# A change to a kernel

A Trainium2 kernel in raw Bass. Each change is traced through the code before it is run; then its result is given, and at the end why.

## The inputs

From the reference program:

~~~python
D_MODEL = 1024
BATCH = 1
SEQ = 512
DEPTH = 1
HEAD_DIM = 64
MIX_WIDTH = D_MODEL
ATTN_WIDTH = MIX_WIDTH // 2
ATTN_Q_HEADS = ATTN_WIDTH // HEAD_DIM
ATTN_KV_HEADS = 2
KV_WIDTH = ATTN_KV_HEADS * HEAD_DIM
WINDOW = 128
ATTN_BLOCK = 128
RWKV_WIDTH = MIX_WIDTH // 4
RWKV_HEADS = RWKV_WIDTH // HEAD_DIM
DECAY_LORA = 64
ICLR_LORA = 64
RWKV_LN_EPS = 64e-5
GLA_VAL_WIDTH = MIX_WIDTH // 4
GLA_HEADS = 4
GLA_VAL_DIM = GLA_VAL_WIDTH // GLA_HEADS
GLA_KEY_WIDTH = GLA_VAL_WIDTH // 2
GLA_KEY_DIM = GLA_KEY_WIDTH // GLA_HEADS
GLA_GATE_LORA = 16
GLA_GATE_NORMALIZER = 16.0
GLA_CHUNK = 64
IN_SPLITS = (ATTN_WIDTH, KV_WIDTH, KV_WIDTH, ATTN_WIDTH,
             3 * RWKV_WIDTH, RWKV_WIDTH,
             GLA_KEY_WIDTH, GLA_KEY_WIDTH, GLA_VAL_WIDTH, GLA_VAL_WIDTH)
IN_WIDTH = 2 * ATTN_WIDTH + 2 * KV_WIDTH + 4 * RWKV_WIDTH + 2 * GLA_KEY_WIDTH + 2 * GLA_VAL_WIDTH
NORM_EPS = 1e-6
DEPTH_2 = 2
N_META = 16
BLOCK_Q = 128
ROPE_THETA = 10000.0
RMS_EPS = 1e-6
def setup_inputs(seed=0):
    out = dict(first_inputs(seed))
    for name, value in second_inputs(seed + 1).items():
        if name != "x":
            out[name + "_2"] = value
    return out
def setup_inputs(seed=0):
    import zlib
    import numpy as np
    out = dict(_drawn_inputs(seed))
    spreads = {}
    factors = {'attn_sinks': 4.357,
     'rwkv_mu_w': 8.0,
     'rwkv_a0': 4.001,
     'rwkv_k_k': 5.165,
     'rwkv_k_a': 2.887,
     'rwkv_ln_w': 3.394,
     'rwkv_ln_b': 4.687,
     'gla_gk_b': 3.448,
     'gla_norm_w': 3.373,
     'da_lambda_q1_2': 8.0,
     'da_subln_2': 3.265,
     'dsa_norm_2': 4.327,
     'dsa_idx_k_norm_2': 5.623,
     'ffn_norm_2': 2.877,
     'ffn_conv_b_2': 2.923}
    for name, (base, spread) in spreads.items():
        noise = np.random.default_rng([zlib.crc32(name.encode()), seed]).standard_normal(out[name].shape)
        drawn = base * np.exp(spread * noise) if base else spread * noise
        out[name] = __import__('jax').numpy.asarray(drawn.astype(out[name].dtype))
    for name, factor in factors.items():
        out[name] = (out[name] * factor).astype(out[name].dtype)
    return out
~~~

## The kernel

This version passes the check below. Parts that the changes do not touch are left out, as marked.

~~~python
import math
from contextlib import ExitStack
import numpy as np
from concourse import mybir
P = 128
D = 1024
KT = D // P
T1 = 512
META = 16
T2 = T1 + META
HALF = T2 // 2
FFN = 2816
FT = FFN // P
RING = 8
RAW = 4
SPLIT = 2
# ... lines 17 to 33 left out
N_OUT = 8
N_DA = 24
N_DSA = 31
N_UP = 2 * FT
N_DOWN = 3 * KT
S_IN1 = N_ADA
S_OUT1 = S_IN1 + N_IN1
S_DA = S_OUT1 + N_OUT
S_DAO = S_DA + N_DA
S_UP0 = S_DAO + N_OUT
S_DOWN0 = S_UP0 + N_UP
S_DSA = S_DOWN0 + N_DOWN
S_DSAO = S_DSA + N_DSA
S_UP1 = S_DSAO + N_OUT
S_DOWN1 = S_UP1 + N_UP
N_SLOTS = S_DOWN1 + N_DOWN
def build(nc, ins, out_t):
# ... lines 51 to 57 left out
    def sb(name, shape, dt=F32):
        return ctx.enter_context(nc.sbuf_tensor(name, shape, dt))
    def sem(name):
        return ctx.enter_context(nc.semaphore(name))
    class Steps:
        def __init__(self, eng, counter):
            self.eng, self.counter, self.n = eng, counter, 0
        def did(self, ins):
            ins.then_inc(self.counter, 1)
            self.n += 1
            return ins
        def settle(self):
            self.eng.wait_ge(self.counter, self.n)
        def link(self, ins):
            self.did(ins)
            self.settle()
    psum = ctx.enter_context(nc.psum_tensor("banks", [P, 8, 512], F32))
# ... lines 75 to 77 left out
    ones = sb("ones", [P, P])
    identb = sb("identb", [P, P], BF16)
    causalb = sb("causalb", [P, P], BF16)
    rs = sb("rs", [P, T2])
    ada = sb("ada", [P, 24])
    small = sb("small", [P, 64])
    stat = sb("stat", [P, 4, 8])
    stat2 = sb("stat2", [P, 8])
# ... lines 86 to 110 left out
    def col(name, i=0, n=1):
        a = COL[name][0] + i
        return cols[:, a:a + n]
# ... lines 114 to 191 left out
    ARENA2 = 29376
    raw = sb("raw", [P, RAW, KT * P])
    w_hi = sb("w_hi", [P, SPLIT, KT * P], F32R)
    w_lo = sb("w_lo", [P, SPLIT, KT * P], F32R)
    hn_hi = sb("hn_hi", [P, KT, T2], F32R)
    hn_lo = sb("hn_lo", [P, KT, T2], F32R)
    sq = sb("sq", [P, 2, T2])
# ... lines 199 to 201 left out
    cosT = cb.take(T2)
    sinT = cb.take(T2)
    kz = cb.take(8, T2)
    rope_buf = cb.take(2, 4, T2)
    oT = rope_buf.rearrange("p a b t -> p (a b) t")
    vch = cb.take(2, T2)
    wch = vch[:, 0, :]
# ... lines 209 to 213 left out
    assert cb.at <= ARENA2 - 8 * 2 * T2 - 5 * 1024
    cb.at = ARENA2 - 8 * 2 * T2 - 5 * 1024
    vtok = cb.take(5, 1024)
# ... lines 217 to 222 stand in the diff
    a_lo = third.enter_context(nc.sbuf_tensor("a_lo", [P, FT, T2], F32R))
    u_in = third.enter_context(nc.sbuf_tensor("u_in", [P, 4, T2 + 2], F32))
    u_c = third.enter_context(nc.sbuf_tensor("u_c", [P, 4, T2], F32))
    third.close()
    def rope_t(i, j):
        return rope_buf[:, i % 2, j, :]
    def prob(u, c, maps=2):
        return prob_buf[:, u % 4, c, :] if maps == 2 else prob_flat[:, u % 4, :]
    def prob1(j):
        return prob_flat[:, j, :]
    w_loaded = [sem(f"w_loaded{r}") for r in range(RING)]
    raw_loaded = [sem(f"raw_loaded{r}") for r in range(RAW)]
    names = """slot_used params_in x_in consts_in meta_in out_stored dve_step act_step pool_step
# ... lines 236 to 238 left out
        g_absz g_ln g_cum g_diff g_exp g_lvl g_score g_taken g_zero g_tr g_trc g_qk g_sc g_sd g_ops g_ost g_osq g_osum g_ovar g_ostd g_done
        r_zero r_kkraw r_kksq r_kksum r_kkstd r_decay r_exps r_ready r_bon r_bonsum r_prod r_masked r_tokps r_toksb
# ... lines 241 to 248 stand in the diff
    block = ctx.enter_context(nc.Block())
    def bank(b, n=T1):
        return psum[:, b, 0:n]
    def pair(g, parts=P):
        return psum[0:parts, 2 * (g % 3):2 * (g % 3) + 2, 0:HALF]
    def halves(v):
        return v.rearrange("p (a b) -> p a b", a=2)
# ... lines 256 to 264 left out
    def y1(g):
        return y1_buf[:, g, :]
# ... lines 267 to 269 left out
    EPS = 1e-6
# ... lines 271 to 284 left out
        return banks_of(2 * (n % 3) + c if n < 4 else 2 + 2 * c, n)
    def sc_sb(v, n):
# ... lines 287 to 296 stand in the diff
                t = slice(a * HALF, (a + 1) * HALF)
                o = psum[:, 2 * (g % 3) + a, 0:HALF]
                mm(o, w[0][:, j, :], x[0][:, k, t], start=first, stop=False)
# ... lines 300 to 321 stand in the diff
            pe.wait_ge(S["v_ch"], base + j + 1)
            if j >= 1:
                pe.wait_ge(S["v_tok"], base + j)
# ... lines 325 to 327 left out
            last.then_inc(S["v_tr"], 1)
        def attention(maps, heads, base_u, base_sc):
# ... lines 330 to 369 left out
            def values(u):
                hd, n, w = units[u]
                pe.wait_ge(S["a_pt"], base_u + u + 1)
                if u >= 1:
                    pe.wait_ge(S["a_o"], base_u + u)
                e = (hd * maps // 2) * P
                for j in range(n + 1):
                    kj = TILES[j][1]
                    last = mm(psum[:, 7, 0:w], vtok[0:kj, j, e:e + P], pt[0:kj, u % 2, j * w:(j + 1) * w], start=j == 0, stop=j == n)
                last.then_inc(S["a_pv"], 1)
# ... lines 380 to 388 left out
        def residual(s0, base, first_free):
            for g in range(KT):
                w = slot(s0 + g)
                if g >= 3:
                    pe.wait_ge(S["res_done"], base + g - 2)
                else:
                    first_free(g)
# ... lines 396 to 406 stand in the diff
                if g >= 3:
                    pe.wait_ge(S["res_done"], base + g - 2)
                else:
                    pe.wait_ge(S["u_evac"], N_UP * (i + 1))
                for part in range(3):
                    w = slot(n)
                    for k in range(8 * part, min(8 * part + 8, FT)):
                        if g == 0:
                            pe.wait_ge(S["a_ready"], FT * i + k + 1)
# ... lines 416 to 426 stand in the diff
                pe.wait_ge(S["v_ch"], g - 16 + 1)
        def da_after(g):
# ... lines 429 to 436 left out
        for hd in range(8):
            pe.wait_ge(S["hd_sq"], hd + 1)
            if hd >= 3:
                pe.wait_ge(S["hd_var"], hd - 2)
            for a in range(2):
                last = mm(psum[:, 2 * (hd % 3) + a, 0:HALF], ones[:, :], prob(hd, 1)[:, a * HALF:(a + 1) * HALF], start=True, stop=True)
            last.then_inc(S["hd_sum"], 1)
# ... lines 444 to 453 stand in the diff
                pe.wait_ge(S["ki_normed"], 1)
            elif g == 6:
                pe.wait_ge(S["wi_ch"], 1)
# ... lines 457 to 475 left out
        for i, (n, hd) in enumerate([(n, hd) for n in range(1, 5) for hd in range(8)]):
# ... lines 477 to 482 left out
            else:
                for a in range(2):
                    last = mm(psum[0:16, 2 * (i % 3) + a, 0:HALF], q, ki2[:, a * HALF:(a + 1) * HALF], start=True, stop=True)
# ... lines 486 to 492 stand in the diff
                v_transpose(g - 24, 8)
        project(S_DSA, range(7, N_DSA), 4, dsa_free2, dsa_after)
        v_transpose(7, 8)
        for b in range(2):
            pe.wait_ge(scattered[b], 128 * 9)
        pe.wait_ge(S["v_tok"], 16)
        attention(1, 16, 40, 80)
# ... lines 500 to 590 stand in the diff
                m = 4 * p + r
# ... lines 592 to 604 stand in the diff
                hd, n, w = units[u]
                act.wait_ge(S["a_max"], base_u + u + 1)
# ... lines 607 to 613 left out
            def copy_pt(u):
# ... lines 615 to 620 left out
                else:
                    A(pt[:, u % 2, 0:64], psum[:, 6, 0:64], ACT.Copy)
                    A(pt[0:16, u % 2, 64:80], psum[0:16, 6, 64:80], ACT.Copy).then_inc(S["a_pt"], 1)
            def out(u):
                hd, n, w = units[u]
                act.wait_ge(S["a_pv"], base_u + u + 1)
                r = slice(0, P) if maps == 2 else slice(64 * (hd % 2), 64 * (hd % 2) + 64)
# ... lines 628 to 634 stand in the diff
                if u + LA_ACT < len(units):
                    exps(u + LA_ACT)
                copy_pt(u)
# ... lines 638 to 691 stand in the diff
            A(prob(hd, 1), oT[:, hd, :], ACT.Square).then_inc(S["hd_sq"], 1)
            if hd:
                act.wait_ge(S["hd_var"], hd)
                A(prob(hd - 1, 0), prob(hd - 1, 0), ACT.Sqrt).then_inc(S["hd_std"], 1)
            if hd >= 2:
                head_high(hd - 2)
        act.wait_ge(S["hd_var"], 8)
# ... lines 699 to 713 stand in the diff
        ahead(S_DSA + 4)
        ahead(S_DSA + 5)
# ... lines 716 to 723 stand in the diff
        for i, (n, hd) in enumerate([(n, hd) for n in range(1, 5) for hd in range(8)]):
# ... lines 725 to 727 left out
            A(sc_sb(prob1(i % 2), n), idx_bank(i, n), ACT.Relu, scale=0.125).then_inc(S["i_relu"], 1)
        act.wait_ge(S["qz_zero"], 3)
        for i in range(10, 18):
            ahead(S_DSA + 7 + 2 * (i - 10))
            if i > 10:
# ... lines 733 to 765 stand in the diff
            a, b = pair(g), pair(g + 1)
            V.tensor_tensor(halves(rope_t(i, 0)), a, cos2, ALU.mult)
# ... lines 768 to 781 stand in the diff
                hd, n, w = units[u]
# ... lines 783 to 796 left out
            def normalise(u):
# ... lines 798 to 802 left out
                if maps == 2:
                    st.did(V.tensor_scalar(s[:, 7:8], s[:, 7:8], nlam[0:w], None, ALU.mult))
                    st.link(V.tensor_scalar(p0, p0, s[:, 6:7], None, ALU.mult))
                    V.scalar_tensor_tensor(out=p0, in0=prob(u, 1)[0:w, 0:keys(n)], scalar=s[:, 7:8], in1=p0, op0=ALU.mult, op1=ALU.add).then_inc(S["a_prob"], 1)
# ... lines 807 to 810 left out
            for u in range(len(units)):
# ... lines 812 to 828 stand in the diff
                st.link(V.tensor_scalar(c, u[:, 2:T2 + 2], w[2], col("conv_b", n), ALU.mult, ALU.add))
                st.link(V.scalar_tensor_tensor(out=c, in0=u[:, 1:T2 + 1], scalar=w[1], in1=c, op0=ALU.mult, op1=ALU.add))
                V.scalar_tensor_tensor(out=c, in0=u[:, 0:T2], scalar=w[0], in1=c, op0=ALU.mult, op1=ALU.add).then_inc(S["conv_done"], 1)
                if g % 2:
# ... lines 833 to 850 stand in the diff
            V.tensor_scalar(halves(prob(hd, 0)), pair(hd), 1.0 / P, EPS, ALU.mult, ALU.add).then_inc(S["hd_var"], 1)
            ve.wait_ge(S["hd_std"], hd + 1)
# ... lines 853 to 867 stand in the diff
        ve.wait_ge(scattered[0], 128 * 5)
        for j in range(2):
            V.scalar_tensor_tensor(out=halves(rope_t(1, 2 + j)), in0=pair(4 + j), scalar=col("idx_norm", j), in1=halves(rope_t(1, 0)),
# ... lines 871 to 887 left out
        for i, (n, hd) in enumerate([(n, hd) for n in range(1, 5) for hd in range(8)]):
# ... lines 889 to 901 left out
        def take_eight(r):
# ... lines 903 to 905 left out
            st.link(V.match_replace(out=s, in_to_replace=top8[0:w, :], in_values=s, imm_value=SELECTED))
# ... lines 907 to 920 stand in the diff
    @block.sync
    def _(sp):
        sp.dma_start(cond, ins["cond"]).then_inc(S["c_in"], 16)
        sp.dma_start(cols[:, :], ins["columns"]).then_inc(S["params_in"], 16)
        for r in range(RING):
            sp.dma_start(ring[:, r, :], ins["weights"][r]).then_inc(w_loaded[r], 16)
# ... lines 927 to 946 left out
        for n in range(S_IN1 + 10, S_DA):
            refill(n)
            j = n - S_IN1 - 16
            if 0 <= j < N_GATE:
                if j:
                    sp.wait_ge(S["gate_used"], j)
                sp.dma_start(gate_w, ins["gate_w"][j]).then_inc(S["gate_in"], 16)
# ... lines 954 to 966 stand in the diff
            sp.dma_start(out_t[:, k:k + 2, :], h[:, k:k + 2, META:T2]).then_inc(S["out_stored"], 16)
        sp.wait_ge(S["out_stored"], 16 * (KT // 2))
    @block.tensor
    def _(pe):
        mm = nc.tensor.matmul
# ... lines 972 to 1055 left out
        for lv in range(8):
            if lv < 7:
                pe.wait_ge(S["g_lvl"], lv + 1)
            if lv == 0:
# ... lines 1060 to 1072 stand in the diff
            last.then_inc(S["g_tr"], 1)
        pe.wait_ge(S["g_qk"], 1)
# ... lines 1075 to 1176 left out
        st = Steps(pool, S["pool_step"])
# ... lines 1178 to 1187 left out
    def _(act):
        A = nc.scalar.activation
        st = Steps(act, S["act_step"])
# ... lines 1191 to 1225 left out
        evac(gz, 12, ACT.Identity, bias=col("gk_b")).then_inc(done, 1)
        take(13)
        evac(gq, 13, scale=32.0 ** -0.5).then_inc(done, 1)
# ... lines 1229 to 1298 left out
        for i in range(2):
# ... lines 1300 to 1317 left out
            for c in range(8):
# ... lines 1319 to 1324 left out
                A(sg[:, i, c * 64:(c + 1) * 64], psum[:, 4 + c % 2, 0:64], ACT.Copy).then_inc(S["r_ysb"], 1)
            act.wait_ge(S["r_cent"], i + 1)
            A(r_e[:, 0, :], sg[:, i, :], ACT.Square).then_inc(S["r_ysq"], 1)
            act.wait_ge(S["r_yvar"], i + 1)
            A(r_e[:, 1, :], r_e[:, 1, :], ACT.Sqrt).then_inc(S["r_ystd"], 1)
        for g in range(N_OUT):
# ... lines 1331 to 1336 stand in the diff
    @block.vector
    def _(ve):
        V = nc.vector
        st = Steps(ve, S["dve_step"])
        V.memset(ones[:, :], 1.0).then_inc(S["zero_cols"], 1)
# ... lines 1342 to 1351 left out
        V.tensor_scalar(rs[:, 0:T1], bank(1), 1.0 / D, 1e-6, ALU.mult, ALU.add).then_inc(S["norm_var"], 1)
# ... lines 1353 to 1360 left out
        st.link(V.scalar_tensor_tensor(out=small[:, 8:16], in0=ada[:, 8:16], scalar=1.0, in1=col("norm_pre", 0, 8), op0=ALU.add, op1=ALU.mult))
# ... lines 1362 to 1366 left out
            V.tensor_scalar(h1[:, k, 1:T1 + 1], h1[:, k, 1:T1 + 1], ada[:, k:k + 1], None, ALU.add).then_inc(S["hn_ready"], 1)
# ... lines 1368 to 1380 left out
        V.scalar_tensor_tensor(out=norm_tmp[:, 0:T1], in0=gz, scalar=-1.0, in1=gz, op0=ALU.mult, op1=ALU.min).then_inc(S["g_absz"], 1)
# ... lines 1382 to 1395 left out
        st.link(V.scalar_tensor_tensor(out=gz, in0=gz, scalar=0.0, in1=norm_tmp[:, 0:T1], op0=ALU.min, op1=ALU.subtract))
# ... lines 1397 to 1488 left out
        for i in range(2):
# ... lines 1490 to 1557 left out
            V.scalar_tensor_tensor(out=sg[:, i, :], in0=bank(0), scalar=-1.0 / 64, in1=sg[:, i, :], op0=ALU.mult, op1=ALU.add).then_inc(S["r_cent"], 1)
            ve.wait_ge(S["r_ysum"], i + 1)
            V.tensor_scalar(r_e[:, 1, :], bank(1), 1.0 / 64, 64e-5, ALU.mult, ALU.add).then_inc(S["r_yvar"], 1)
            ve.wait_ge(S["r_ystd"], i + 1)
            st.link(V.reciprocal(r_e[:, 1, :], r_e[:, 1, :]))
# ... lines 1563 to 1577 stand in the diff
    k, m = w.shape
# ... lines 1579 to 1593 left out
def _layout(a):
# ... lines 1595 to 1597 left out
    cut = np.cumsum([512, 128, 128, 512, 768, 256, 128, 128, 256, 256])
# ... lines 1599 to 1625 left out
    weights = np.concatenate(streams, axis=0)
# ... lines 1627 to 1636 left out
    parts = {
# ... lines 1638 to 1659 left out
def _constants():
# ... lines 1661 to 1682 left out
    return {
# ... lines 1684 to 1688 left out
        "cosT": np.tile(np.cos(ang).T, (4, 1)).astype(f32), "sinT": np.tile(np.sin(ang).T, (4, 1)).astype(f32),
    }
def kernel(**inputs):
# ... lines 1692 to 1695 left out
    ins = {k[3:]: nc.dram_tensor(k, v.shape, mybir.dt.from_np(v.dtype), kind="ExternalInput").ap() for k, v in arrays.items()}
# ... lines 1697 to 1701 left out
~~~

## The check

Each version is built for the chip and then run in the instruction-level simulator with its race detector on. The run must end, and the outputs must be finite and agree with the reference within bounds. A version can fail by a data race, a semaphore race, a deadlock, NaN or inf, wrong values, a read of memory that it has not written, or a refusal by the build. The simulator fills memory that was never written with NaN and refuses most reads of bytes that still belong to an earlier tile.

## Change 1, to the kernel above

~~~diff
--- before.py
+++ after.py
@@ -217,6 +217,12 @@
     qz = cb.take(8, 2, T2)
     qiz = vtok.rearrange("p a b -> p (a b)")[:, 0:8 * T2].rearrange("p (a b t) -> p a b t", a=4, b=2)
     second.close()
+    heads_out = ExitStack()
+    heads_out.enter_context(nc.sbuf_tensor("ahead_of_o_lo", [P, 2 * T2], F32))
+    o_lo = heads_out.enter_context(nc.sbuf_tensor("o_lo", [P, KT, T2], F32R))
+    heads_out.enter_context(nc.sbuf_tensor("ahead_of_o_hi", [P, ARENA2 - 8 * 2 * T2 - 10 * T2], F32))
+    o_hi = heads_out.enter_context(nc.sbuf_tensor("o_hi", [P, KT, T2], F32R))
+    heads_out.close()
     third = ExitStack()
     third.enter_context(nc.sbuf_tensor("tables_again", [P, 2 * T2], F32))
     a_hi = third.enter_context(nc.sbuf_tensor("a_hi", [P, FT, T2], F32R))
@@ -241,8 +247,8 @@
         r_nready r_tps r_tsb r_xps r_wps r_t1sb r_wsb r_ups r_usb r_sps r_ssb r_yps r_ysb
         r_mean r_cent r_ysq r_ysum r_yvar r_ystd r_done x_upd x1_done
             rope_in qz_zero lam_prod lam_sum lam_exp rope_read rope_done v_ch v_tr v_tok a_sc a_max a_exp a_prob a_tr a_pt a_pv a_o
-            hd_sq hd_sum hd_var hd_std hd_done res_done u_zero u_evac conv_done silu_done a_ready
-            w_hi_done w_split sq_used normed x_hi o_hi o_split prod_done a_hi_done final_done
+            hd_sq hd_sum hd_var hd_std hd_done res_done u_evac conv_done silu_done a_ready
+            w_hi_done w_split_d w_split_p sq_used x_hi o_hi o_split prod_done a_hi_done final_done
             ki_sq ki_sum ki_var ki_std ki_normed ki_done wi_ch wi_tr i_sc i_relu i_acc""".split()
     scattered = [sem(f"scattered{i}") for i in range(2)]
     S = {n: sem(n) for n in names}
@@ -287,10 +293,22 @@
         return v[:, 0:keys(n)] if n < 4 else halves(v[0:16, :])
     def hn_base(v):
         return KT * (v - 1)
+    POOL_SLOTS = range(S_DSA + 7, S_DSAO + 2)
+    def split_of(n):
+        if n in POOL_SLOTS:
+            return S["w_split_p"], n - POOL_SLOTS.start + 1
+        earlier = n - S_DA + 1
+        return S["w_split_d"], earlier if n < POOL_SLOTS.start else earlier - len(POOL_SLOTS)
+    def square_sum(v):
+        return prob1(0) if v == 2 else u_c[:, 0, :]
+    def square(v, k):
+        if k == 0:
+            return square_sum(v)
+        return prob1(1 + k % 2) if v == 2 else sq[:, k % 2, :]
     def tensor_block2(pe):
         mm = nc.tensor.matmul
         def slot(n):
-            pe.wait_ge(S["w_split"], n - S_DA + 1)
+            pe.wait_ge(*split_of(n))
             return [w[:, (n - S_DA) % SPLIT, :].rearrange("p (k m) -> p k m", k=KT) for w in (w_hi, w_lo)]
         def both(g, w, x, j, k, first, last):
             for a in range(2):
@@ -300,22 +318,22 @@
                 mm(o, w[0][:, j, :], x[1][:, k, t], start=False, stop=False)
                 ins_ = mm(o, w[1][:, j, :], x[0][:, k, t], start=False, stop=last)
             return ins_
-        def sums(v):
-            for k in range(KT):
-                pe.wait_ge(S["norm_sq"], KT * v + k + 1)
-                for a in range(2):
-                    last = mm(psum[:, 6 + a, 0:HALF], ones[:, :], sq[:, k % 2, a * HALF:(a + 1) * HALF], start=k == 0, stop=k == KT - 1)
-                last.then_inc(S["sq_used"], 1)
+        def norm_sum(v):
+            pe.wait_ge(S["sq_used"], (KT - 1) * (v - 1))
+            for a in range(2):
+                last = mm(psum[:, 6 + a, 0:HALF], ones[:, :], square_sum(v)[:, a * HALF:(a + 1) * HALF], start=True, stop=True)
+            last.then_inc(S["norm_sum"], 1)
         def project(s0, groups, v, free, after=None):
             for g in groups:
                 w = slot(s0 + g)
-                if g >= 3:
-                    free(g - 3)
+                free(g)
                 for k in range(KT):
                     if g == 0:
                         pe.wait_ge(S["hn_ready"], hn_base(v) + k + 1)
                     last = both(g, w, (hn_hi, hn_lo), k, k, k == 0, k == KT - 1)
                 last.then_inc(S["slot_used"], 1)
+                if g == 0:
+                    norm_sum(v)
                 if after:
                     after(g)
         def v_transpose(j, base):
@@ -396,11 +414,16 @@
                 for k in range(KT):
                     if g == 0:
                         pe.wait_ge(S["o_split"], base // 2 + k + 1)
-                    last = both(g, w, (hn_hi, hn_lo), k, k, k == 0, k == KT - 1)
+                    last = both(g, w, (o_hi, o_lo), k, k, k == 0, k == KT - 1)
                 last.then_inc(S["slot_used"], 1)
+        def residual_read(g, base):
+            pe.wait_ge(S["res_done"], base + (7, 8, 6)[g])
         def ffn(i, v, s_up, s_down, base):
             def free(g):
-                pe.wait_ge(S["u_evac"], N_UP * i + g + 1)
+                if g < 3:
+                    residual_read(g, base - 8)
+                else:
+                    pe.wait_ge(S["u_evac"], N_UP * i + g - 2)
             project(s_up, range(N_UP), v, free)
             n = s_down
             for g in range(KT):
@@ -416,11 +439,13 @@
                         last = both(g, w, (a_hi, a_lo), k % 8, k, k == 0, k == FT - 1)
                     last.then_inc(S["slot_used"], 1)
                     n += 1
-        sums(2)
         pe.wait_ge(S["lam_prod"], 1)
         mm(psum[:, 0, 0:2], ones[:, :], stat2[:, 0:2], start=True, stop=True).then_inc(S["lam_sum"], 1)
         pe.wait_ge(S["lam_exp"], 1)
         def da_free(g):
+            g -= 3
+            if g < 0:
+                return
             if g < 16:
                 pe.wait_ge(S["rope_read"], g // 2 + 1)
             else:
@@ -444,10 +469,12 @@
         def da_o_free(g):
             pe.wait_ge(S["hd_var"], 8)
         residual(S_DAO, 0, da_o_free)
-        sums(3)
         ffn(0, 3, S_UP0, S_DOWN0, 8)
-        sums(4)
         def dsa_free(g):
+            if g < 3:
+                residual_read(g, 8)
+                return
+            g -= 3
             if g < 4:
                 pe.wait_ge(S["rope_read"], 8 + g // 2 + 1)
             elif g < 6:
@@ -486,7 +513,7 @@
             last.then_inc(S["i_sc"], 1)
         pe.wait_ge(S["i_relu"], 32)
         def dsa_free2(g):
-            if g >= 7:
+            if g >= 10:
                 dsa_free(g)
         def dsa_after(g):
             if g > 23:
@@ -500,91 +527,59 @@
         def dsa_o_free(g):
             pe.wait_ge(S["a_max"], 120)
         residual(S_DSAO, 16, dsa_o_free)
-        sums(5)
         ffn(1, 5, S_UP1, S_DOWN1, 24)
-        sums(6)
+        norm_sum(6)
     def pool_block2(pool):
         g = nc.gpsimd
         def weight_rest(n):
             pool.wait_ge(S["w_hi_done"], n - S_DA + 1)
             w = (n - S_DA) % SPLIT
-            g.tensor_tensor(w_lo[:, w, :], raw[:, (n - S_DA) % RAW, :], w_hi[:, w, :].bitcast(F32), ALU.subtract).then_inc(S["w_split"], 1)
+            g.tensor_tensor(w_lo[:, w, :], raw[:, (n - S_DA) % RAW, :], w_hi[:, w, :].bitcast(F32), ALU.subtract).then_inc(S["w_split_p"], 1)
         def output_rests(base):
             for k in range(KT):
                 pool.wait_ge(S["o_hi"], base + k + 1)
-                g.tensor_tensor(hn_lo[:, k, :], oT[:, k, :], hn_hi[:, k, :].bitcast(F32), ALU.subtract).then_inc(S["o_split"], 1)
-        def ffn(i, s_up):
-            def product_rest(m):
-                pool.wait_ge(S["a_hi_done"], FT * i + m + 1)
-                g.tensor_tensor(a_lo[:, m, :], u_c[:, (2 * m + 1) % 4, :], a_hi[:, m, :].bitcast(F32), ALU.subtract).then_inc(S["a_ready"], 1)
-            for j in range(2, N_UP + 2):
-                weight_rest(s_up + j)
-                if j >= 5 and j % 2:
-                    product_rest((j - 5) // 2)
-            product_rest(FT - 1)
-            for j in range(N_UP + 2, N_UP + N_DOWN):
-                weight_rest(s_up + j)
-        for n in range(S_DA, S_DA + 2):
-            weight_rest(n)
+                g.tensor_tensor(o_lo[:, k, :], oT[:, k, :], o_hi[:, k, :].bitcast(F32), ALU.subtract).then_inc(S["o_split"], 1)
         pool.wait_ge(S["x1_done"], KT)
         g.memset(qz, 0.0).then_inc(S["qz_zero"], 1)
-        for n in range(S_DA + 2, S_DAO + 2):
-            weight_rest(n)
         output_rests(0)
-        for n in range(S_DAO + 2, S_UP0 + 2):
-            weight_rest(n)
-        ffn(0, S_UP0)
-        for n in range(S_DSA, S_DSA + 7):
-            weight_rest(n)
-            if n in (S_DSA + 2, S_DSA + 3):
-                half = 2 * (n - S_DSA - 2)
-                for p in range(half, half + 2):
-                    z = g.memset(qiz[:, p], 0.0)
-                if half:
-                    z.then_inc(S["qz_zero"], 1)
-            elif n in (S_DSA + 4, S_DSA + 5):
-                half = 4 * (n - S_DSA - 4)
-                for p in range(half, half + 4):
-                    z = g.memset(qz[:, p], 0.0)
-                if half:
-                    z.then_inc(S["qz_zero"], 1)
-        for n in range(S_DSA + 7, S_DSAO + 2):
+        pool.wait_ge(S["norm_var"], 5)
+        g.memset(qiz, 0.0).then_inc(S["qz_zero"], 1)
+        g.memset(qz, 0.0).then_inc(S["qz_zero"], 1)
+        for n in POOL_SLOTS:
             weight_rest(n)
         output_rests(8)
-        for n in range(S_DSAO + 2, S_UP1 + 2):
-            weight_rest(n)
-        ffn(1, S_UP1)
+    def weight_high(act, n):
+        if n >= N_SLOTS:
+            return
+        act.wait_ge(S["slot_used"], max(S_DA, n - SPLIT + 1))
+        j = n - S_DA
+        act.wait_ge(raw_loaded[j % RAW], 16 * (j // RAW + 1))
+        nc.scalar.activation(w_hi[:, j % SPLIT, :], raw[:, j % RAW, :], ACT.Copy).then_inc(S["w_hi_done"], 1)
     def act_block2(act):
         A = nc.scalar.activation
         st = Steps(act, S["act_step"])
         st.n = 1
-        act.wait_ge(S["x1_done"], KT)
+        act.wait_ge(S["lam_sum"], 1)
+        A(stat2[:, 2:4], psum[:, 0, 0:2], ACT.Exp).then_inc(S["lam_exp"], 1)
         act.dma_start(cosT, ins["cosT"]).then_inc(S["rope_in"], 16)
         act.dma_start(sinT, ins["sinT"]).then_inc(S["rope_in"], 16)
-        def weight_high(n):
-            if n >= N_SLOTS:
-                return
-            if n >= S_DA + SPLIT:
-                act.wait_ge(S["slot_used"], n - SPLIT + 1)
-            j = n - S_DA
-            act.wait_ge(raw_loaded[j % RAW], 16 * (j // RAW + 1))
-            A(w_hi[:, j % SPLIT, :], raw[:, j % RAW, :], ACT.Copy).then_inc(S["w_hi_done"], 1)
         def ahead(n):
-            weight_high(n + SPLIT)
-        def squares(v, ready):
-            for k in range(KT):
-                ready(k)
-                if KT * (v - 2) + k >= 2:
-                    act.wait_ge(S["sq_used"], KT * (v - 2) + k - 1)
-                if k < 2 and v > 2:
-                    act.wait_ge(S["hn_ready"], hn_base(v - 1) + KT)
-                A(sq[:, k % 2, :], h[:, k, :], ACT.Square).then_inc(S["norm_sq"], 1)
+            weight_high(act, n + SPLIT)
+        def norm_tile(v, k, gain):
+            if v < 6:
+                A(hn_hi[:, k, :], h[:, k, :], ACT.Identity, scale=gain(k)).then_inc(S["x_hi"], 1)
+            if k >= 3:
+                act.wait_ge(S["sq_used"], (KT - 1) * (v - 2) + k - 2)
+            A(square(v, k), h[:, k, :], ACT.Square).then_inc(S["norm_sq"], 1)
+        def norm_root(v):
             act.wait_ge(S["norm_var"], v + 1)
             A(rs[:, :], rs[:, :], ACT.Sqrt).then_inc(S["norm_std"], 1)
-        def norm_highs(v):
-            for k in range(KT):
-                act.wait_ge(S["normed"], KT * (v - 2) + k + 1)
-                A(hn_hi[:, k, :], sq[:, k % 2, :], ACT.Copy).then_inc(S["x_hi"], 1)
+        def residual(v, s0, parts, base, gain=None):
+            for g in range(KT):
+                for part in range(parts):
+                    ahead(s0 + parts * g + part)
+                act.wait_ge(S["res_done"], base + g + 1)
+                norm_tile(v, g, gain)
         def scatter(i, p, dst):
             act.wait_ge(S["rope_done"], i + 1)
             for r in range(4):
@@ -592,13 +587,6 @@
                 for half, src in enumerate((rope_t(i, 0), rope_t(i, 3))):
                     at = 64 * (m % 2) + 32 * half
                     act.dma_start(dst(m)[at:at + 32], src[32 * r:32 * r + 32, :]).then_inc(scattered[i % 2], 16)
-        def values(s0, g0, base):
-            for j in range(8):
-                act.wait_ge(S["slot_used"], s0 + g0 + j + 1)
-                if j >= 2:
-                    act.wait_ge(S["v_tr"], base + j - 1)
-                A(halves(vch[:, j % 2, :]), pair(g0 + j), ACT.Copy).then_inc(S["v_ch"], 1)
-                ahead(s0 + g0 + j)
         def attention(maps, heads, base_u, base_sc):
             units = [(hd, n, w) for hd in range(heads) for n, w in TILES]
             def exps(u):
@@ -628,7 +616,7 @@
                 A(oT[r, hd * maps // 2, n * P:n * P + w], psum[r, 7, 0:w], ACT.Copy).then_inc(S["a_o"], 1)
                 if maps == 1 and u % 10 == 9:
                     act.wait_ge(S["a_o"], base_u + u + 1)
-                    A(hn_hi[:, u // 10, :], oT[:, u // 10, :], ACT.Copy).then_inc(S["o_hi"], 1)
+                    A(o_hi[:, u // 10, :], oT[:, u // 10, :], ACT.Copy).then_inc(S["o_hi"], 1)
             for u in range(LA_ACT):
                 exps(u)
             for u in range(len(units)):
@@ -638,54 +626,45 @@
                 if u:
                     out(u - 1)
             out(len(units) - 1)
-        def ffn(i, s_up):
+        def ffn(i, v, s_up):
             def product_high(m):
                 act.wait_ge(S["prod_done"], FT * i + m + 1)
                 A(a_hi[:, m, :], u_c[:, (2 * m + 1) % 4, :], ACT.Copy).then_inc(S["a_hi_done"], 1)
             for g in range(N_UP):
-                act.wait_ge(S["slot_used"], s_up + g + 1)
+                ahead(s_up + g)
                 if g == 0:
-                    act.wait_ge(S["u_zero"], i + 1)
-                if g >= 4:
-                    act.wait_ge(S["conv_done"], N_UP * i + g - 3)
-                A(halves(u_in[:, g % 4, 2:T2 + 2]), pair(g), ACT.Copy).then_inc(S["u_evac"], 1)
-                ahead(s_up + g)
+                    norm_root(v)
                 if g % 2:
                     act.wait_ge(S["conv_done"], N_UP * i + g)
                     A(u_c[:, (g - 1) % 4, :], u_c[:, (g - 1) % 4, :], ACT.Silu).then_inc(S["silu_done"], 1)
                 elif g:
                     product_high(g // 2 - 1)
             product_high(FT - 1)
-            for j in range(N_DOWN):
-                ahead(s_up + N_UP + j)
-        def x1_ready(k):
+        act.wait_ge(S["meta_in"], 16)
+        for k in range(KT):
             act.wait_ge(S["x1_done"], k + 1)
-            act.wait_ge(S["meta_in"], 16)
-        for n in range(S_DA, S_DA + SPLIT):
-            act.wait_ge(S["slot_used"], S_DA)
-            weight_high(n)
-        squares(2, x1_ready)
-        act.wait_ge(S["lam_sum"], 1)
-        A(stat2[:, 2:4], psum[:, 0, 0:2], ACT.Exp).then_inc(S["lam_exp"], 1)
-        norm_highs(2)
+            norm_tile(2, k, lambda k: col("da_norm", k))
         def to_q(m):
             return qz[:, m // 2, m % 2, :]
         def to_k(m):
             return kz[:, m // 2, :]
         for i in range(8):
             ahead(S_DA + 2 * i)
+            if i == 0:
+                norm_root(2)
             if i == 1:
                 act.wait_ge(S["qz_zero"], 1)
             if i:
                 scatter(i - 1, (i - 1) % 4, to_q if i <= 4 else to_k)
             ahead(S_DA + 2 * i + 1)
         scatter(7, 3, to_k)
-        values(S_DA, 16, 0)
+        for g in range(16, N_DA):
+            ahead(S_DA + g)
         attention(2, 8, 0, 0)
         act.wait_ge(S["a_prob"], 40)
         def head_high(hd):
             act.wait_ge(S["hd_done"], hd + 1)
-            A(hn_hi[:, hd, :], oT[:, hd, :], ACT.Copy).then_inc(S["o_hi"], 1)
+            A(o_hi[:, hd, :], oT[:, hd, :], ACT.Copy).then_inc(S["o_hi"], 1)
         for hd in range(8):
             if hd >= 2:
                 act.wait_ge(S["hd_sum"], hd - 1)
@@ -699,15 +678,15 @@
         A(prob(7, 0), prob(7, 0), ACT.Sqrt).then_inc(S["hd_std"], 1)
         head_high(6)
         head_high(7)
-        for g in range(N_OUT):
-            ahead(S_DAO + g)
-        squares(3, lambda k: act.wait_ge(S["res_done"], k + 1))
-        norm_highs(3)
-        ffn(0, S_UP0)
-        squares(4, lambda k: act.wait_ge(S["res_done"], 8 + k + 1))
-        norm_highs(4)
+        residual(3, S_DAO, 1, 0, lambda k: col("ffn_norm", k))
+        act.dma_start(cosT, ins["cosT"]).then_inc(S["rope_in"], 16)
+        act.dma_start(sinT, ins["sinT"]).then_inc(S["rope_in"], 16)
+        ffn(0, 3, S_UP0)
+        residual(4, S_DOWN0, 3, 8, lambda k: col("dsa_norm", k))
         for i in range(8, 10):
             ahead(S_DSA + 2 * i - 16)
+            if i == 8:
+                norm_root(4)
             ahead(S_DSA + 2 * i - 15)
             act.wait_ge(S["qz_zero"], 2)
             scatter(i, i - 8, lambda m: qiz[:, m // 2, m % 2, :])
@@ -716,8 +695,6 @@
         act.wait_ge(S["slot_used"], S_DSA + 6)
         A(halves(prob1(0)), pair(4), ACT.Square)
         A(halves(prob1(1)), pair(5), ACT.Square).then_inc(S["ki_sq"], 1)
-        act.wait_ge(S["slot_used"], S_DSA + 7)
-        A(halves(wch), pair(6), ACT.Copy).then_inc(S["wi_ch"], 1)
         ahead(S_DSA + 6)
         act.wait_ge(S["ki_var"], 1)
         A(rope_t(1, 0), rope_t(1, 0), ACT.Sqrt).then_inc(S["ki_std"], 1)
@@ -733,33 +710,46 @@
                 scatter(i - 1, (i - 11) % 4, to_q if i <= 14 else to_k)
             ahead(S_DSA + 8 + 2 * (i - 10))
         scatter(17, 3, to_k)
-        values(S_DSA, 23, 8)
+        for g in range(23, N_DSA):
+            ahead(S_DSA + g)
         attention(1, 16, 40, 80)
-        for g in range(N_OUT):
-            ahead(S_DSAO + g)
-        squares(5, lambda k: act.wait_ge(S["res_done"], 16 + k + 1))
-        norm_highs(5)
-        ffn(1, S_UP1)
-        squares(6, lambda k: act.wait_ge(S["res_done"], 24 + k + 1))
+        residual(5, S_DSAO, 1, 16, lambda k: col("ffn_norm", 8 + k))
+        ffn(1, 5, S_UP1)
+        residual(6, S_DOWN1, 3, 24)
+        norm_root(6)
     def vector_block2(ve, st):
         V = nc.vector
-        def norm_scale(v):
-            ve.wait_ge(S["sq_used"], KT * (v - 1))
+        def weight_low(n):
+            if n >= N_SLOTS:
+                return
+            ve.wait_ge(S["w_hi_done"], n - S_DA + 1)
+            w = (n - S_DA) % SPLIT
+            V.tensor_tensor(w_lo[:, w, :], raw[:, (n - S_DA) % RAW, :], w_hi[:, w, :].bitcast(F32), ALU.subtract).then_inc(S["w_split_d"], 1)
+        def norm_tile(v, k, gain):
+            if v < 6:
+                ve.wait_ge(S["x_hi"], KT * (v - 2) + k + 1)
+                V.scalar_tensor_tensor(out=hn_lo[:, k, :], in0=h[:, k, :], scalar=gain(k), in1=hn_hi[:, k, :].bitcast(F32),
+                                       op0=ALU.mult, op1=ALU.subtract).then_inc(S["hn_ready"], 1)
+            if k:
+                ve.wait_ge(S["norm_sq"], KT * v + k + 1)
+                if k > 1:
+                    ve.wait_ge(S["sq_used"], (KT - 1) * (v - 2) + k - 1)
+                V.tensor_tensor(square_sum(v), square_sum(v), square(v, k), ALU.add).then_inc(S["sq_used"], 1)
+        def norm_scale(v, between=None):
+            ve.wait_ge(S["norm_sum"], v + 1)
             V.tensor_scalar(halves(rs[:, :]), psum[:, 6:8, 0:HALF], 1.0 / D, EPS, ALU.mult, ALU.add).then_inc(S["norm_var"], 1)
+            if between is not None:
+                weight_low(between)
             ve.wait_ge(S["norm_std"], v + 1)
             st.link(V.reciprocal(rs[:, :], rs[:, :]))
-        def norm(v, gain):
-            norm_scale(v)
-            for k in range(KT + 1):
-                if k < KT:
-                    if k >= 2:
-                        ve.wait_ge(S["hn_ready"], hn_base(v) + k - 1)
-                    V.scalar_tensor_tensor(out=sq[:, k % 2, :], in0=h[:, k, :], scalar=gain(k), in1=rs[:, :], op0=ALU.mult, op1=ALU.mult).then_inc(S["normed"], 1)
-                if k:
-                    ve.wait_ge(S["x_hi"], KT * (v - 2) + k)
-                    V.tensor_tensor(hn_lo[:, k - 1, :], sq[:, (k - 1) % 2, :], hn_hi[:, k - 1, :].bitcast(F32), ALU.subtract).then_inc(S["hn_ready"], 1)
+        def scale_tables():
+            st.did(V.tensor_tensor(cosT, cosT, rs[:, :], ALU.mult))
+            st.link(V.tensor_tensor(sinT, sinT, rs[:, :], ALU.mult))
+        rs2 = halves(rs[:, :])
         cos2, sin2 = halves(cosT), halves(sinT)
-        def rope(i, s0, g):
+        def rope(i, s0, g, lows=True):
+            if lows and g:
+                weight_low(s0 + g + 2)
             ve.wait_ge(S["slot_used"], s0 + g + 2)
             if i >= 2:
                 ve.wait_ge(scattered[i % 2], 128 * (i // 2))
@@ -768,14 +758,24 @@
             V.tensor_tensor(halves(rope_t(i, 1)), b, sin2, ALU.mult)
             V.tensor_tensor(halves(rope_t(i, 2)), a, sin2, ALU.mult)
             V.tensor_tensor(halves(rope_t(i, 3)), b, cos2, ALU.mult).then_inc(S["rope_read"], 1)
+            if lows and g:
+                weight_low(s0 + g + 3)
             ve.wait_ge(S["rope_read"], i + 1)
             V.tensor_tensor(rope_t(i, 0), rope_t(i, 0), rope_t(i, 1), ALU.subtract)
             V.tensor_tensor(rope_t(i, 3), rope_t(i, 3), rope_t(i, 2), ALU.add).then_inc(S["rope_done"], 1)
-        def values(base):
-            for j in range(8):
+        def values(s0, g0, base, lows):
+            def to_tokens(j):
                 ve.wait_ge(S["v_tr"], base + j + 1)
                 V.tensor_copy(vtok[:, 0:4, j * P:(j + 1) * P], psum[:, 6, :].rearrange("p (n m) -> p n m", n=4))
                 V.tensor_copy(vtok[0:16, 4, j * P:(j + 1) * P], psum[0:16, 7, 0:P]).then_inc(S["v_tok"], 1)
+            for j in range(8):
+                ve.wait_ge(S["slot_used"], s0 + g0 + j + 1)
+                V.tensor_tensor(halves(vch[:, j % 2, :]), pair(g0 + j), rs2, ALU.mult).then_inc(S["v_ch"], 1)
+                if lows:
+                    weight_low(s0 + g0 + j + 2)
+                if j:
+                    to_tokens(j - 1)
+            to_tokens(7)
         def attention(maps, heads, base_u, base_sc):
             units = [(hd, n, w) for hd in range(heads) for n, w in TILES]
             def soft(u):
@@ -812,17 +812,31 @@
                 if u + LA_DVE < len(units):
                     soft(u + LA_DVE)
                 normalise(u)
-        def residual(ready, base):
+        def residual(v, s0, parts, base, gain=None):
             for g in range(KT):
-                ve.wait_ge(S["slot_used"], ready(g))
+                for part in range(parts):
+                    n = s0 + parts * g + part
+                    if part < parts - 1:
+                        weight_low(n + 2)
+                ve.wait_ge(S["slot_used"], n + 1)
                 V.tensor_tensor(halves(h[:, g, :]), halves(h[:, g, :]), pair(g), ALU.add).then_inc(S["res_done"], 1)
-        def ffn(i, s_up, s_down, base):
-            V.memset(u_in[:, :, 0:2], 0.0).then_inc(S["u_zero"], 1)
+                weight_low(n + 2)
+                norm_tile(v, g, gain)
+        def ffn(i, v, s_up, s_down, base, gain=None):
+            st.link(V.memset(u_in[:, :, 0:2], 0.0))
+            norm_scale(v, s_up + 2)
+            def product_rest(m):
+                ve.wait_ge(S["a_hi_done"], FT * i + m + 1)
+                V.tensor_tensor(a_lo[:, m, :], u_c[:, (2 * m + 1) % 4, :], a_hi[:, m, :].bitcast(F32), ALU.subtract).then_inc(S["a_ready"], 1)
             for g in range(N_UP):
                 n = N_UP * i + g
+                ve.wait_ge(S["slot_used"], s_up + g + 1)
+                V.tensor_tensor(halves(u_in[:, g % 4, 2:T2 + 2]), pair(g), rs2, ALU.mult).then_inc(S["u_evac"], 1)
+                if g == 0:
+                    weight_low(s_up + 3)
+                elif g > 1:
+                    weight_low(s_up + g + 2)
                 ve.wait_ge(S["u_evac"], n + 1)
-                if g >= 5 and g % 2:
-                    ve.wait_ge(S["a_ready"], FT * i + (g - 3) // 2)
                 w = [col("conv_w", 3 * N_UP * i + N_UP * j + g) for j in range(3)]
                 c = u_c[:, g % 4, :]
                 u = u_in[:, g % 4, :]
@@ -833,18 +847,36 @@
                     ve.wait_ge(S["silu_done"], (n + 1) // 2)
                     ve.wait_ge(S["conv_done"], n + 1)
                     V.tensor_tensor(c, u_c[:, (g - 1) % 4, :], c, ALU.mult).then_inc(S["prod_done"], 1)
-                    ve.wait_ge(S["prod_done"], (n + 1) // 2)
-            residual(lambda g: s_down + 3 * (g + 1), base)
-        V.tensor_tensor(stat2[:, 0:2], col("lam_q", 0, 2), col("lam_k", 0, 2), ALU.mult).then_inc(S["lam_prod"], 1)
-        norm(2, lambda k: col("da_norm", k))
+                elif g:
+                    product_rest(g // 2 - 1)
+            product_rest(FT - 1)
+            residual(v + 1, s_down, 3, base, gain)
+        ve.wait_ge(S["norm_sum"], 2)
+        V.tensor_scalar(rs[:, 0:T1], bank(1), 1.0 / D, 1e-6, ALU.mult, ALU.add).then_inc(S["norm_var"], 1)
+        weight_low(S_DA)
+        weight_low(S_DA + 1)
+        ve.wait_ge(S["norm_std"], 2)
+        st.link(V.reciprocal(rs[:, 0:T1], rs[:, 0:T1]))
+        scaled = st.n
+        for g in range(KT + 2):
+            if g < KT:
+                st.did(V.scalar_tensor_tensor(out=y1(g), in0=y1(g), scalar=small[:, 16 + g:17 + g], in1=rs[:, 0:T1], op0=ALU.mult, op1=ALU.mult))
+            if 0 < g <= KT:
+                ve.wait_ge(S["dve_step"], scaled + g)
+                V.tensor_tensor(h[:, g - 1, META:T2], h[:, g - 1, META:T2], y1(g - 1), ALU.add).then_inc(S["x1_done"], 1)
+            if g > 1:
+                norm_tile(2, g - 2, lambda k: col("da_norm", k))
         ve.wait_ge(S["lam_exp"], 1)
         st.link(V.tensor_tensor(stat2[:, 4:5], stat2[:, 3:4], stat2[:, 2:3], ALU.subtract))
         st.did(V.tensor_scalar(stat2[:, 4:5], stat2[:, 4:5], -LAMBDA_INIT, None, ALU.add))
         st.link(V.tensor_scalar(stat2[:, 5:6], col("subln"), 1.0 - LAMBDA_INIT, None, ALU.mult))
+        norm_scale(2, S_DA + 2)
         ve.wait_ge(S["rope_in"], 32)
+        scale_tables()
+        weight_low(S_DA + 3)
         for i in range(8):
             rope(i, S_DA, 2 * i)
-        values(0)
+        values(S_DA, 16, 0, True)
         attention(2, 8, 0, 0)
         for hd in range(8):
             ve.wait_ge(S["hd_sum"], hd + 1)
@@ -853,15 +885,23 @@
             st.link(V.reciprocal(prob(hd, 0), prob(hd, 0)))
             V.scalar_tensor_tensor(out=oT[:, hd, :], in0=oT[:, hd, :], scalar=stat2[:, 5:6], in1=prob(hd, 0), op0=ALU.mult, op1=ALU.mult).then_inc(S["hd_done"], 1)
             ve.wait_ge(S["hd_done"], hd + 1)
-        residual(lambda g: S_DAO + g + 1, 0)
-        norm(3, lambda k: col("ffn_norm", k))
-        ffn(0, S_UP0, S_DOWN0, 8)
-        norm(4, lambda k: col("dsa_norm", k))
+        residual(3, S_DAO, 1, 0, lambda k: col("ffn_norm", k))
+        ffn(0, 3, S_UP0, S_DOWN0, 8, lambda k: col("dsa_norm", k))
+        norm_scale(4, S_DSA + 2)
+        ve.wait_ge(S["rope_in"], 64)
+        scale_tables()
+        weight_low(S_DSA + 3)
         for i in range(2):
             rope(8 + i, S_DSA, 2 * i)
+        weight_low(S_DSA + 6)
+        ve.wait_ge(S["slot_used"], S_DSA + 7)
+        V.tensor_tensor(halves(wch), pair(6), rs2, ALU.mult).then_inc(S["wi_ch"], 1)
+        ve.wait_ge(scattered[1], 128 * 5)
+        st.link(V.tensor_tensor(rope_t(1, 1), rs[:, :], rs[:, :], ALU.mult))
         ve.wait_ge(S["ki_sum"], 1)
-        ve.wait_ge(scattered[1], 128 * 5)
-        V.tensor_scalar(halves(rope_t(1, 0)), psum[:, 6:8, 0:HALF], 1.0 / 256, EPS, ALU.mult, ALU.add).then_inc(S["ki_var"], 1)
+        st.link(V.scalar_tensor_tensor(out=halves(rope_t(1, 0)), in0=psum[:, 6:8, 0:HALF], scalar=1.0 / 256, in1=halves(rope_t(1, 1)),
+                                       op0=ALU.mult, op1=ALU.mult))
+        V.tensor_scalar(rope_t(1, 0), rope_t(1, 0), EPS, None, ALU.add).then_inc(S["ki_var"], 1)
         ve.wait_ge(S["ki_std"], 1)
         st.link(V.reciprocal(rope_t(1, 0), rope_t(1, 0)))
         ve.wait_ge(S["wi_ch"], 1)
@@ -907,14 +947,13 @@
             if r % 16 == 15:
                 st.link(V.tensor_scalar(s, s, SELECTED, -BIG, ALU.not_equal, ALU.mult))
         for i in range(8):
-            rope(10 + i, S_DSA, 7 + 2 * i)
+            rope(10 + i, S_DSA, 7 + 2 * i, lows=False)
             for r in range(8):
                 take_eight(8 * i + r)
-        values(8)
+        values(S_DSA, 23, 8, False)
         attention(1, 16, 40, 80)
-        residual(lambda g: S_DSAO + g + 1, 16)
-        norm(5, lambda k: col("ffn_norm", 8 + k))
-        ffn(1, S_UP1, S_DOWN1, 24)
+        residual(5, S_DSAO, 1, 16, lambda k: col("ffn_norm", 8 + k))
+        ffn(1, 5, S_UP1, S_DOWN1, 24)
         norm_scale(6)
         for k in range(KT):
             V.scalar_tensor_tensor(out=h[:, k, :], in0=h[:, k, :], scalar=col("final_norm", k), in1=rs[:, :], op0=ALU.mult, op1=ALU.mult).then_inc(S["final_done"], 1)
@@ -954,13 +993,8 @@
         sp.wait_ge(S["slot_used"], S_OUT1 + 1)
         for r in range(RAW):
             sp.dma_start(raw[:, r, :], ins["weights"][S_DA + r]).then_inc(raw_loaded[r], 16)
-        turns = (N_SLOTS - S_DA) // RAW
-        with sp.Fori(1, turns) as turn:
-            for r in range(RAW):
-                sp.wait_ge(S["w_split"], turn * RAW + (r - RAW + 1))
-                sp.dma_start(raw[:, r, :], ins["weights"][turn * RAW + (S_DA + r)]).then_inc(raw_loaded[r], 16)
-        for j in range(turns * RAW, N_SLOTS - S_DA):
-            sp.wait_ge(S["w_split"], j - RAW + 1)
+        for j in range(RAW, N_SLOTS - S_DA):
+            sp.wait_ge(*split_of(S_DA + j - RAW))
             sp.dma_start(raw[:, j % RAW, :], ins["weights"][S_DA + j]).then_inc(raw_loaded[j % RAW], 16)
         for k in range(0, KT, 2):
             sp.wait_ge(S["final_done"], k + 2)
@@ -1060,13 +1094,14 @@
                 pe.wait_ge(S["s1_out"], 16)
             else:
                 pe.wait_ge(S["g_taken"], 4 * lv)
-            for hd in range(4):
-                r = slice(32 * hd, 32 * hd + 32)
-                for c in range(4):
-                    t = slice(c * P, (c + 1) * P)
+            for c in range(4):
+                t = slice(c * P, (c + 1) * P)
+                for hd in range(4):
+                    r = slice(32 * hd, 32 * hd + 32)
                     kl, ql = (g_kl[r, lv % 2, t], g_ql[r, lv % 2, t]) if lv < 7 else (gk[r, t], gq[r, t])
-                    last = mm(psum[:, hd, c * P:(c + 1) * P], kl, ql, start=True, stop=True)
-                last.then_inc(S["g_score"], 1)
+                    last = mm(psum[:, hd, t], kl, ql, start=True, stop=True)
+                    if c == 3:
+                        last.then_inc(S["g_score"], 1)
         for j in range(2):
             for c in range(4):
                 last = nc.tensor.transpose(psum[:, 4 + j, c * P:(c + 1) * P], gv[:, j, c * P:(c + 1) * P], ident[:, :])
@@ -1331,6 +1366,8 @@
             act.wait_ge(S["slot_used"], S_OUT1 + g + 1)
             A(y1(g), bank(g), ACT.Copy)
             A(hn1[:, g, 0:T1], bank(g), ACT.Square).then_inc(S["norm_sq"], 1)
+        for n in range(S_DA, S_DA + SPLIT):
+            weight_high(act, n)
         act.wait_ge(S["norm_var"], 2)
         A(rs[:, 0:T1], rs[:, 0:T1], ACT.Sqrt).then_inc(S["norm_std"], 1)
         act_block2(act)
@@ -1563,15 +1600,7 @@
             st.link(V.scalar_tensor_tensor(out=r_e[:, 1, :], in0=sg[:, i, :], scalar=col("ln_w", i), in1=r_e[:, 1, :], op0=ALU.mult, op1=ALU.mult))
             st.link(V.scalar_tensor_tensor(out=r_e[:, 1, :], in0=r_e[:, 1, :], scalar=col("ln_b", i), in1=mix[:, 4 + i, :], op0=ALU.add, op1=ALU.add))
             V.tensor_tensor(mix[:, 4 + i, :], r_e[:, 1, :], rgate[:, i, :], ALU.mult).then_inc(S["r_done"], 1)
-        ve.wait_ge(S["norm_sum"], 2)
-        V.tensor_scalar(rs[:, 0:T1], bank(1), 1.0 / D, 1e-6, ALU.mult, ALU.add).then_inc(S["norm_var"], 1)
-        ve.wait_ge(S["norm_std"], 2)
-        st.link(V.reciprocal(rs[:, 0:T1], rs[:, 0:T1]))
-        for g in range(KT):
-            st.did(V.scalar_tensor_tensor(out=y1(g), in0=y1(g), scalar=small[:, 16 + g:17 + g], in1=rs[:, 0:T1], op0=ALU.mult, op1=ALU.mult))
-        st.settle()
-        for g in range(KT):
-            V.tensor_tensor(h[:, g, META:T2], h[:, g, META:T2], y1(g), ALU.add).then_inc(S["x1_done"], 1)
+        V.tensor_tensor(stat2[:, 0:2], col("lam_q", 0, 2), col("lam_k", 0, 2), ALU.mult).then_inc(S["lam_prod"], 1)
         vector_block2(ve, st)
     ctx.close()
 def _groups(w):
~~~

### Trace

1. Hunks in order.
 - Views `o_lo`, `o_hi` are laid into the closed arena.
 - Semaphores: `u_zero`, `normed`, `w_split` go; `w_split_d`, `w_split_p` come.
 - Helpers `split_of`, `square_sum`, `square` are added.
 - PE: `sums` becomes `norm_sum` after group 0; `free` takes g itself; the residual reads `o_hi`/`o_lo`; `residual_read` is new.
 - Pool: only `POOL_SLOTS`, the output rests and three memsets remain.
 - ACT: `norm_tile`, `norm_root`, table DMAs moved and repeated, value and FFN evacuations dropped.
 - DVE: `weight_low`, unscaled `hn`, scaled tables, evacuations times `rs2`, `product_rest`.
 - SP: refills unrolled. `g_score` loops swapped. Two weight highs go before `norm_var` 2; `lam_prod` moves earlier.

2. Algebra. `hn` now holds h times gain, without `rs`. `rs` is per token, so it commutes with the projection. Rope takes it through `cosT`/`sinT`; values, `wch` and `u_in` take `rs2`. Does the index-key norm break? The variance becomes sum/256 times `rs*rs` plus EPS, and its reciprocal root multiplies the raw key. The missing `rs` comes from the scaled tables if the omitted key-rope lines use them. The form is consistent.

3. Arena offsets in floats, T2=528. `o_lo` starts at 1056 and ends at 5280, exactly `kz`. `o_hi` starts at 29376-8448=20928 and ends at 25152, the first half of `qz`. In the sparse attention `o_hi` is written during the loop at u=9,19,... Does it kill a live query? At u=10k+9, heads 2k and 2k+1 are finished. Tile k covers query slot k, and k<=2k+1. `o_lo` tile k covers `kz` slot k, used by heads 2k and 2k+1 since `to_k` gives m//2. ACT has waited for `a_pv` and `a_o`; Pool waits for `o_hi`. Both are dead by then.

4. `third`: a_hi 1056..12672, a_lo to 24288, u_in to 26408, u_c to 28520. `square_sum(3)` writes `u_c[:, 0]` at 26408 while PE reads `o_hi`, which ends at 25152: disjoint. `u_in` overlaps `o_hi`, but its memset follows `residual`, where DVE has waited for all eight `slot_used`. For v=4 and 6, `u_c[0]` was last read by product 20, before `res_done`.

5. Sum counters. DVE increments `sq_used` seven times per norm. v=2: `norm_sum` waits for 7. v=6: 7*5=35, five norms. ACT at k=3 waits for 7(v-2)+1, when square 1, the same parity, is consumed. DVE at k=2 waits for its own k=1 add, so the accumulating read is ordered by a semaphore; the Trainium skill's page on VectorE says the DRAIN alone would not do it. `norm_sum` raises `norm_sum` to v+1, which `norm_scale` awaits, given block 1's two.

6. DVE weight order. `S_DA`, +1; `between` +2; then +3; rope i=1 does 4,5, i=7 does 16,17; values do 18..25; residual 2..9 relative to `S_DAO`, so UP 0,1. FFN: +2, +3, nothing at g=1, then g+2 up to 45, which is DOWN 1. Down residual: 2..25, so DSA 0,1. Then +2, +3, 4,5, 6; Pool starts at +7 and stops at `S_DSAO`+1. `residual(5)` resumes at +2. No slot is skipped or doubled, and `split_of` subtracts the Pool count afterwards.

7. Deadlock in the first trips? PE g=0 finishes, then `norm_sum`. ACT `ahead(S_DA)` precedes `norm_root`; DVE issues `norm_var`, lows +2, then awaits `norm_std`. Rope 1 needs low 4: ACT `ahead(S_DA+2)` needs PE g=2, whose low was +2. Low 5 needs `ahead(S_DA+3)` after `scatter(0)`, which needs `rope_done` 1. PE g=3 needs `rope_read` 1. It advances. Middle trip i=2: low 6 needs PE g=4, freed by `rope_read` 1.

8. Values. At j=1, `to_tokens(0)` awaits `v_tr` 1; PE's transposes appear between groups (that offset is omitted), while lows 18 and 19 are already issued. Writing `vch[j%2]` follows `to_tokens(j-2)`, which proves the transpose of j-2 complete. The last trip j=7 does low 25, needing `ahead(S_DA+23)`, then token 7.

9. FFN. g=0: `weight_low(s_up+3)` needs `ahead(s_up+1)`, hence PE g=1; its pair is free by `residual_read(1)`=8. Pair 0 was last read at residual group 6 (count 7), pair 2 at group 5 (count 6). g=2: low 4, then `product_rest(0)` waits for ACT, which waited `prod_done` 1. The overwrite of `u_c[1]` comes at g=5, after that rest. g=43: low 45, then `product_rest(21)` feeds `a_ready` 22. The removed `prod_done` wait is covered through `a_hi_done`. `u_in[g%4]` is reused after `conv_done` was awaited at an odd group.

10. Down residual: part 0 needs low n+2, ACT `ahead` for n, PE slot n, in line. Last slots return by `n >= N_SLOTS`. ACT awaits `res_done` only after the three aheads, so DVE can reach the add.

11. Memsets. Pool waits for `norm_var` 5, which follows `norm_sum(4)` on PE, hence all down matmuls and the read of `u_c[0]`. `qiz` and `qz` are then free; ACT awaits `qz_zero` 2 and 3. Pool's later lows do not block slots below `S_DSA+7`.

12. Table reload. ACT issues it after `rope_done` 8 and the residual, so the old scaled reads are over; DVE awaits 64. The second pair starts only after DVE passed 32, so no increment can stand in for another.

13. DSA start. DVE low 6 needs `ahead(S_DSA+4)` after `scatter(9)`, needing `rope_done` 10, issued before. `scattered[1]` reaches 128*5 with i=9. `dsa_free` subtracts 3, and `dsa_free2` at g>=10 equals the old 7.

14. PSUM. `norm_sum` writes banks 6 and 7; the value transposes wait for `v_ch`, which DVE issues after reading them. `ki_sq` comes after ACT's `norm_root`. The lambda matmul in bank 0 follows block 1's norm sums in PE order; their wait for the squares of all y1 is in omitted lines. The swapped `g_score` loops give each head its own bank and closed column groups; restarting a bank clears bits, not data, as the Trainium skill's PSUM page states.

15. Earlier starts. `w_hi`, `w_lo`, `hn_hi`, `prob1` and the first table DMA are now written while `y1` may still be live. `slot_used >= S_DA` covers PE's weight reads. DVE awaits `scaled + g` before adding `y1(g-1)`, and ACT awaits `x1_done`. Whether `y1_buf` or `hn1` lies under these buffers is in omitted lines, so no overlap can be claimed.

16. Operands: each DVE instruction has at most one PSUM input, and Pool touches none. SP's refill of `raw` waits for the split of four slots earlier, which follows ACT's read.

17. Weighing: no printed line shows a fault. The riskiest visible access is `o_hi` written over `qz` during attention, closed by `act.wait_ge(S["a_pv"], base_u + u + 1)` and k<=2k+1. The remaining doubt is the block 1 placement of step 15, which would show as a race. The forecast is a pass.

Verdict before the run: it passes the check (chance of passing: 77 in 100).

### Result

The version passed the check. It also gave the right result on a Trainium2 chip.

## Why change 1 passed

A near version deadlocked:

~~~text
DeadlockException: Deadlock detected!
simulate(): machine quiescent with 60 timeline(s) still parked — deadlock:
  core 0 I-14204: parked on SemWait { wait: SyncWait { sync_type: semaphore, id: 205, ant_name: Some("x1_done"), wait_mode: sem_ge_imm, wait_value: Some(8), wait_reg: None }, receive_overhead_ns: 35 }
  core 0 I-14747: parked on SemWait { wait: SyncWait { sync_type: semaphore, id: 205, ant_name: Some("x1_done"), wait_mode: sem_ge_imm, wait_value: Some(8), wait_reg: None }, receive_overhead_ns: 4 }
[cut]
~~~

From that version to this one:

~~~diff
--- before.py
+++ after.py
@@ -562,5 +562,4 @@
         act.wait_ge(S["lam_sum"], 1)
         A(stat2[:, 2:4], psum[:, 0, 0:2], ACT.Exp).then_inc(S["lam_exp"], 1)
-        act.wait_ge(S["x1_done"], KT)
         act.dma_start(cosT, ins["cosT"]).then_inc(S["rope_in"], 16)
         act.dma_start(sinT, ins["sinT"]).then_inc(S["rope_in"], 16)
~~~

The fragile place is the new handshake over block 1's output tiles. DVE issues `x1_done` for tile g-1 and then `norm_tile(2, g - 2, ...)`, which opens with `ve.wait_ge(S["x_hi"], KT * (v - 2) + k + 1)`. ACT raises `x_hi` only inside its own loop, so ACT must be able to start tile 0 while `x1_done` is small. The passing version has `act.wait_ge(S["x1_done"], k + 1)` per tile. DVE issues add k in trip k+1 and first needs `x_hi` k+1 in trip k+2, so each wait is fed.

The near version also kept `act.wait_ge(S["x1_done"], KT)` ahead of the table DMAs. By the code, DVE reaches trip g=2 with `x1_done` at 2 and waits for `x_hi` 1; ACT waits for 8 and never issues it. The message prints two waits on `x1_done` at 8. They are likely ACT's extra wait and Pool's before `g.memset(qz, 0.0)`, the latter only a victim.

In the kernel before the change the same ACT wait was harmless: DVE issued all eight `x1_done` increments before `norm(2, ...)`. The deciding rule comes from the code: a wait may not ask for increments that sit behind its own later work.

The trace in hindsight. The forecast was right. The pass is reached, but the decisive handshake is barely traced: step 7 starts at group 0 of the projection, after the `x1_done` loop, and step 15 only notes that "ACT awaits `x1_done`", without setting `k + 1` against DVE's wait for `x_hi`. Step 17 names the `o_hi` overlay instead, whose offsets (20928 to 25152) recount correctly. Steps 14 and 15 leaned on left-out lines about the squares and about what lies under the early writes. The clean run settles that doubt for the simulator's race check, and the chip gave the right result.

To carry over. When a loop that published all its tiles first is changed to consume another engine's reply per tile, check every wait that engine meets before its first reply. A leftover wait for the full count, here `KT`, closes a cycle.
